# A change to a kernel

A Trainium2 kernel in Tile. Each change is traced through the code before it is run; then its result is given, and at the end why.

## The inputs

From the reference program:

~~~python
D_MODEL = 1024
BATCH = 1
SEQ = 1024
DEPTH = 2
HEAD_DIM = 64
DSW_GROUPS = ((128, 1), (512, 4), (2048, 16))
DSW_HEADS_PER_GROUP = 4
DSW_HEADS = DSW_HEADS_PER_GROUP * len(DSW_GROUPS)
SB_HEADS = D_MODEL // (4 * HEAD_DIM)
W_A = DSW_HEADS * HEAD_DIM
W_B = SB_HEADS * HEAD_DIM
OUT_A = DSW_HEADS_PER_GROUP * HEAD_DIM
OUT_B = W_B
N_IN = 3 * W_A + 3 * W_B + 2 * D_MODEL
BLOCK = 128
D_FF = 2816
CONV_WIDTH = 3
RMS_EPS = 1e-6
kernel_name = "hybrid_dilated_stickbreaking_gated_block"
_drawn_inputs = setup_inputs
def setup_inputs(seed: int = 0) -> dict:
    key = jax.random.key(seed)
    ks = jax.random.split(key, 12)
    f32 = jnp.float32
    x = jax.random.normal(ks[0], (BATCH, SEQ, D_MODEL), f32)
    norm1 = 1.0 + 0.05 * jax.random.normal(ks[1], (DEPTH, D_MODEL), f32)
    w_in = jax.random.normal(ks[2], (DEPTH, D_MODEL, N_IN), f32) * D_MODEL ** -0.5
    b_gate = 0.01 * jax.random.normal(ks[3], (DEPTH, 2 * D_MODEL), f32)
    w_br = jax.random.normal(ks[4], (DEPTH, OUT_A + OUT_B, D_MODEL), f32) * OUT_A ** -0.5
    w_o = jax.random.normal(ks[5], (DEPTH, D_MODEL, D_MODEL), f32) * D_MODEL ** -0.5
    norm2 = 1.0 + 0.05 * jax.random.normal(ks[6], (DEPTH, D_MODEL), f32)
    w_up = jax.random.normal(ks[7], (DEPTH, D_MODEL, 2 * D_FF), f32) * D_MODEL ** -0.5
    conv_w = jax.random.normal(ks[8], (DEPTH, CONV_WIDTH, D_FF), f32) * CONV_WIDTH ** -0.5
    conv_b = 0.01 * jax.random.normal(ks[9], (DEPTH, D_FF), f32)
    w_down = jax.random.normal(ks[10], (DEPTH, D_FF, D_MODEL), f32) * D_FF ** -0.5
    norm_f = 1.0 + 0.05 * jax.random.normal(ks[11], (D_MODEL,), f32)
    return {"x": x, "norm1": norm1, "w_in": w_in, "b_gate": b_gate, "w_br": w_br, "w_o": w_o,
            "norm2": norm2, "w_up": w_up, "conv_w": conv_w, "conv_b": conv_b, "w_down": w_down,
            "norm_f": norm_f}
def setup_inputs(seed=0):
    import zlib
    import numpy as np
    out = dict(_drawn_inputs(seed))
    spreads = {}
    factors = {'b_gate': 25.687, 'conv_b': 7.577}
    for name, (base, spread) in spreads.items():
        noise = np.random.default_rng([zlib.crc32(name.encode()), seed]).standard_normal(out[name].shape)
        drawn = base * np.exp(spread * noise) if base else spread * noise
        out[name] = __import__('jax').numpy.asarray(drawn.astype(out[name].dtype))
    for name, factor in factors.items():
        out[name] = (out[name] * factor).astype(out[name].dtype)
    return out
~~~

## The kernel

This version passes the check below. Parts that the changes do not touch are left out, as marked.

~~~python
import concourse.bass as bass
import concourse.tile as tile
from concourse import mybir
from concourse._compat import with_exitstack
from concourse.masks import make_identity
F32 = mybir.dt.float32
F32R = mybir.dt.float32r
I32 = mybir.dt.int32
BF16 = mybir.dt.bfloat16
AF = mybir.ActivationFunctionType
ALU = mybir.AluOpType
PSUM = bass.MemoryType.PSUM
DRAM = bass.MemoryType.DRAM
P = 128
T = 1024
D = 1024
KD = D // P
HF = 512
DFF = 2816
NF = DFF // P
W_A = 768
OFF_QA, OFF_KA, OFF_VA = 0, W_A, 2 * W_A
OFF_QB, OFF_KB, OFF_VB = 2304, 2560, 2816
OFF_G = 3072
SCALE = 0.125
FAR = 1e30
SLOPES = [2.0 ** (-8.0 * h / 12) for h in range(1, 13)]
EPS = 1e-6
GRP = 2
NRAW = 2
PT = 5
WARM = 6
RATE = (0.7, 0.85, 1.0, 0.9)
AHEAD = 200
def f32(ap):
    return ap.bitcast(F32)
@with_exitstack
def trunk_kernel(ctx, tc, x, norm1, w_in, b_gate, w_br, w_o, norm2, w_up, conv_w, conv_b, w_down, norm_f, out, depth=None, probe=None):
# ... lines 39 to 42 left out
    cp = ctx.enter_context(tc.tile_pool(name="cp", bufs=1))
    sb = ctx.enter_context(tc.tile_pool(name="sb", bufs=1))
    ps = ctx.enter_context(tc.tile_pool(name="ps", bufs=2, space=PSUM))
    dr = ctx.enter_context(tc.tile_pool(name="dr", bufs=1, space=DRAM))
    ident = cp.tile([P, P], F32, name="ident")
    make_identity(nc, ident)
    ones = cp.tile([P, 1], F32, name="ones")
    pool.memset(ones, 1.0)
    eps = cp.tile([P, 1], F32, name="eps")
    pool.memset(eps, EPS)
    zero = cp.tile([P, 1], F32, name="zero")
    pool.memset(zero, 0.0)
    mask_b = cp.tile([P, P], BF16, name="mask_b")
    base0 = cp.tile([P, 256], BF16, name="base0")
    base2 = cp.tile([P, 256], BF16, name="base2")
    def masks():
        t = [sb.tile([P, 256], F32, tag="pt", bufs=PT, name=f"msk{i}") for i in range(3)]
# ... lines 60 to 66 left out
        rem = sb.tile([P, 256], I32, tag="pt", bufs=PT, name="rem")
# ... lines 68 to 72 left out
    g1 = cp.tile([P, 1, KD], F32, name="g1")
    g2 = cp.tile([P, 1, KD], F32, name="g2")
    bg = cp.tile([P, 1, 16], F32, name="bg")
    cw = cp.tile([P, 3, NF], F32, name="cw")
    cb = cp.tile([P, 1, NF], F32, name="cb")
    def columns(dst, src, raw):
        rows = src.shape[0] * (src.shape[1] // P)
        nc.sync.dma_start(raw[:rows, :], src.rearrange("a (c p) -> (a c) p", p=P))
        yield
        pt = ps.tile([P, 512], F32, tag="t", name="pt_c")
        pe.transpose(pt[:, :rows], raw[:rows, :], ident[:rows, :rows])
        dve.tensor_copy(dst.rearrange("p a c -> p (a c)"), pt[:, :rows])
    xs = [dr.tile([P, KD, HF], F32, name=f"xs{n}") for n in range(2)]
    gs = dr.tile([KD, 2, P, 2, HF], F32, name="gs")
    dn = [dr.tile([4, T], F32, name=f"dn{i}") for i in range(2)]
    df = [dr.tile([4, T], F32, name=f"df{i}") for i in range(2)]
    def bank(tag, name):
        return ps.tile([P, 512], F32, tag=tag, name=name)
    def small(name, dtype=F32):
        return sb.tile([P, 512], dtype, tag="pt", bufs=PT, name=name)
    def big(name, dtype=F32):
        return sb.tile([P, 2, T], dtype, tag="e8", bufs=6, name=name)
    def split(hi, lo, src):
        act.copy(hi, src)
        dve.tensor_tensor(lo, src, f32(hi), ALU.subtract)
    def weights(src, cols):
        per = 512 // cols
        got = []
        src = src.rearrange("(k p) n -> p k n", p=P)
        for r in range(0, KD, per):
            raw = sb.tile([P, per, cols], F32, tag="wr", bufs=NRAW, name="w_raw")
            nc.sync.dma_start(raw, src[:, r : r + per, :])
            hi = sb.tile([P, per, cols], F32R, tag="wh", bufs=4, name="w_hi")
            lo = sb.tile([P, per, cols], F32R, tag="wl", bufs=4, name="w_lo")
            split(hi, lo, raw)
            got += [(hi[:, i, :], lo[:, i, :]) for i in range(per)]
        return got
    def product(o, pairs, first=True, last=True):
        n = len(pairs)
        quantum = 2 * 512 // o.shape[-1]
        for i, ((lh, ll), (rh, rl)) in enumerate(pairs):
            pe.matmul(o, lh, rh, start=(first and i == 0), stop=False)
            pe.matmul(o, lh, rl, start=False, stop=False)
            pe.matmul(o, ll, rh, start=False, stop=(last and i == n - 1))
            if i % quantum == quantum - 1 and i < n - 1:
                yield
    def drive(side, main, ratio, lead=0):
        due = 0.0
        for _ in range(lead):
            next(main, 0)
        for _ in side:
            due += ratio
            while due >= 1.0:
                due -= 1.0
                if next(main, 0) == 0:
                    due = -1e9
        for _ in main:
            pass
    def relay(*units, primed=False):
        if not primed:
            next(units[0])
        for i, u in enumerate(units):
            if i + 1 < len(units):
                next(units[i + 1])
            yield from u
    class Dense:
        def __init__(self):
            self.main, self.fill, self.done = [], [], set()
            self.now = self.nxt = None
            self.due = 0.0
        def choose(self):
            if self.main and self.main[0][1] <= self.done:
                name, _, gen = self.main.pop(0)
            elif self.fill:
                name, gen = None, self.fill.pop(0)
            else:
                return None
            next(gen)
            return name, gen
        def step(self):
            while True:
                if self.now is None:
                    self.now = self.nxt or self.choose()
                    if self.now is None:
                        return False
                    self.nxt = self.choose()
                if next(self.now[1], 0) != 0:
                    return True
                self.done.add(self.now[0])
                self.now = None
        def advance(self, rate):
            self.due += rate
            while self.due >= 1.0:
                self.due -= 1.0
                if not self.step():
                    self.due = 0.0
        def until(self, names):
            while not set(names) <= self.done:
                assert self.step(), (names, self.done)
        def finish(self):
            while self.step():
                pass
    def attend(dense, items):
        late = None
        for i, (name, first, rest, rate, make) in enumerate(items):
# ... lines 178 to 194 left out
            def late(f=micro[-1][1], name=name):
                f()
                dense.done.add(name)
            nxt, nmicro = [], None
            pending = items[i + 1] if i + 1 < len(items) else None
            def begin():
                nonlocal pending, nxt, nmicro
                if pending and set(pending[1]) <= dense.done:
                    nxt, nmicro = pending[4]()
                    pending = None
# ... lines 205 to 230 left out
    H = [[None, None], [None, None]]
    def h_part(n, k):
        return H[n][0][:, k, :], H[n][1][:, k, :]
    def new_h(n):
        H[n] = [
            sb.tile([P, KD, HF], F32R, tag=f"hh{n}", name=f"hh{n}"),
            sb.tile([P, KD, HF], F32R, tag=f"hl{n}", name=f"hl{n}"),
        ]
    X = [None, None]
    def new_x(n):
        X[n] = sb.tile([P, KD, HF], F32, tag=f"x{n}", name=f"x{n}")
    ACC = [None, None]
    def norm_add(n, e):
        if e == 0:
            ACC[n] = sb.tile([P, 2, HF], F32, tag="ql", bufs=2, name="nrm")
        acc, sq = ACC[n][:, 0, :], ACC[n][:, 1, :]
        act.activation(sq if e else acc, X[n][:, e, :], AF.Square)
        if e:
            pool.tensor_tensor(acc, acc, sq, ALU.add)
    def norm(n, gain):
        acc = ACC[n][:, 0, :]
        ss = sb.tile([P, 8], F32, tag="ss", bufs=2, name="ss")
        yield
        tot = bank("t", "nrm_t")
        for c in range(4):
            pe.matmul(tot[:, c : c + 1], acc[:, c * P : (c + 1) * P], ones, start=True, stop=True, skip_group_check=True)
        yield
        act.activation(ss[:, 0:4], tot[:, 0:4], AF.Sqrt, bias=eps[:, 0:1], scale=1.0 / D)
        dve.reciprocal(ss[:, 4:8], ss[:, 0:4])
        yield
        rb = bank("t", "nrm_b")
        for c in range(4):
            pe.matmul(rb[:, c * P : (c + 1) * P], ss[:, 4 + c : 5 + c].to_broadcast([P, P]), ident, start=True, stop=True, skip_group_check=True)
        yield
        new_h(n)
        for e in range(KD):
            hf = small("hf")
            dve.scalar_tensor_tensor(hf, X[n][:, e, :], gain[:, e : e + 1], rb, ALU.mult, ALU.mult)
            hi, lo = H[n][0][:, e, :], H[n][1][:, e, :]
            act.copy(hi, hf)
            (pool if e % 2 else dve).tensor_tensor(lo, hf, f32(hi), ALU.subtract)
            if e < KD - 1:
                yield
    R = {}
    def values(key, l, off, tag, tiled):
        w = weights(w_in[l][:, off : off + 256], 256)
        yield
        vt = R[key] = sb.tile([P, 8, 4, P], F32R, tag=tag, name="v_" + tag)
# ... lines 279 to 296 left out
    def view(t, tiled, n):
        if tiled:
            return t.rearrange("p (r n j) -> p n r j", r=4, n=2)[:, n, :, :]
        return t[:, n * HF : (n + 1) * HF]
    def grid(o, tiled):
        return o.rearrange("p (j r) -> p r j", r=4) if tiled else o
    def keys_half(kt, w, n, tiled):
        o = bank("ps", "k_ps")
        yield from product(o, [(w[k], h_part(n, k)) for k in range(KD)])
        og = grid(o, tiled)
        ka, kb = view(kt[:, 0, :], tiled, n), view(kt[:, 1, :], tiled, n)
        act.copy(ka[0:64], og[0:64])
        act.copy(kb[64:128], og[64:128])
        dve.tensor_tensor(ka[64:128], og[0:64], f32(ka[0:64]), ALU.subtract)
        dve.tensor_tensor(kb[0:64], og[64:128], f32(kb[64:128]), ALU.subtract)
        yield
    def queries_half(q, w, n, tiled, scale):
        qt, ql = q
        o = bank("ps", "q_ps")
        yield from product(o, [(w[k], h_part(n, k)) for k in range(KD)])
        og = grid(o, tiled)
        qa, qb, qv = (view(a, tiled, n) for a in (qt[:, 0, :], qt[:, 1, :], ql))
        for q2, src in ((qa, og[0:64]), (qb, og[64:128])):
            act.mul(q2[0:64], src, scale)
            act.mul(q2[64:128], src, scale)
        dve.scalar_tensor_tensor(qv[0:64], og[0:64], scale, f32(qa[0:64]), ALU.mult, ALU.subtract)
        dve.scalar_tensor_tensor(qv[64:128], og[64:128], scale, f32(qb[64:128]), ALU.mult, ALU.subtract)
        yield
    def keys(key, l, off, tiled):
        w = weights(w_in[l][:, off : off + P], P)
        yield
        kt = R[key] = big("kt", F32R)
        for n in range(2):
            yield from keys_half(kt, w, n, tiled)
    def queries(key, l, off, tiled, scale):
        w = weights(w_in[l][:, off : off + P], P)
        yield
        q = R[key] = (big("qt", F32R), sb.tile([P, T], F32R, tag="ql", bufs=2, name="ql"))
        for n in range(2):
            yield from queries_half(q, w, n, tiled, scale)
    def keys_queries(kk, kq, l, offk, offq, scale):
        wk = weights(w_in[l][:, offk : offk + P], P)
        wq = weights(w_in[l][:, offq : offq + P], P)
        yield
        kt = R[kk] = big("kt", F32R)
        q = R[kq] = (big("qt", F32R), sb.tile([P, T], F32R, tag="ql", bufs=2, name="ql"))
        for n in range(2):
            yield from keys_half(kt, wk, n, False)
            yield from queries_half(q, wq, n, False, scale)
    def scores(o, s, q, k, qs, ks):
        qt, ql = q
        r = slice(64 * s, 64 * s + 64)
        pe.matmul(o, qt[:, s, qs], k[:, s, ks], start=True, stop=False, skip_group_check=True)
        pe.matmul(o, ql[r, qs], k[r, s, ks], start=False, stop=True, skip_group_check=True)
    def parts(src, n, name):
        hi, lo = small(name + "h", F32R), small(name + "l", F32R)
        with tc.high_priority(offset=AHEAD):
            split(hi[:, :n], lo[:, :n], src[:, :n])
        return hi, lo
    def fold(dst, o):
        n = o.shape[-1]
        tmp = small("fold")
        with tc.high_priority(offset=AHEAD):
            act.copy(tmp[0:64, :n], o[64:128, :])
            dve.tensor_tensor(dst, o[0:64, :], tmp[0:64, :n], ALU.add)
    def stick_item(pr, s, qp):
# ... lines 363 to 367 left out
        def score(a):
            i = 2 * qp + a
            L = P * (i + 1)
            bt = rows[a] = sb.tile([P, T], F32, tag="p4", bufs=4, name="beta")
# ... lines 372 to 385 left out
        def blocks(kb):
            return [(j, a) for j in range(2) for a in range(2) if kb + j <= 2 * qp + a]
        def turn(kb):
            tp = bank("t", "sb_t")
            todo = blocks(kb)
            for c, (j, a) in enumerate(todo):
                pe.transpose(tp[:, c * P : c * P + P], rows[a][:, (kb + j) * P : (kb + j + 1) * P], ident)
            shared[kb] = parts(tp, len(todo) * P, "sb")
# ... lines 394 to 413 left out
    def near_item(pr, s):
        if s == 0:
            R["st0", pr] = sb.tile([P, 2, 2, 8], F32, tag="st0", bufs=2, name="st0")
        if "on" not in R:
            R["on"] = big("on")
        q, k, vt, on, st = R["q0", pr], R["k0", pr], R["v0"], R["on"], R["st0", pr]
        slot = 2 * pr + s
        got, shared = {}, {}
        def score(m):
            if m == 0:
                shared["bias"] = sb.tile([P, 512], F32, tag="bias", name="bias0")
                dve.tensor_scalar(shared["bias"][:, 0:256], base0, SLOPES[slot], None, ALU.mult)
            if m % 2 == 0:
                got[m // 2] = sb.tile([P, T], F32, tag="p4", bufs=4, name="p0")
# ... lines 428 to 435 left out
            for b, c, zz in todo:
                pp = got[b // 4][:, 256 * (b % 4) + c : 256 * (b % 4) + 256]
                nm = st[:, 0, s, b : b + 1]
                dve.tensor_tensor_reduce(pp, zz, shared["bias"][:, c:256], 1.0, 3e38, ALU.add, ALU.min, nm)
                act.activation(pp, pp, AF.Exp, bias=nm, scale=-1.0, accum_out=st[:, 1, s, b : b + 1])
        def turn(i, some):
            tp = bank("t", "t0")
            w = 0
            for kb, bs in some:
                for b in bs:
                    col = 256 * (b % 4) + (P if b == kb else 0)
                    pe.transpose(tp[:, w * P : (w + 1) * P], got[b // 4][:, col : col + P], ident)
                    w += 1
            shared[i] = parts(tp, w * P, "p0")
        def apply(i, some, n, first, last):
# ... lines 451 to 466 left out
            if last:
                fold(on[64 * s : 64 * s + 64, pr, n * HF : (n + 1) * HF], o)
                if s == 1 and n == 1:
                    tp = bank("t", "st0_t")
                    pe.transpose(tp[0:32, 0:P], st.rearrange("p a s b -> p (a s b)"), ident)
                    row = sb.tile([32, P], F32, tag="pt", bufs=PT, name="st0_r")
# ... lines 473 to 489 left out
    def tok_view(d):
        return d.rearrange("c (n j r) -> j c n r", n=2, r=4)
    def far_item(pr, s, r, share):
        slot = 2 * pr + s
        qk = [(R["q1", pr], R["k1", pr]), (R["q2", pr], R["k2", pr])]
        if s == 0 and r == 0:
            R["st1", pr] = sb.tile([P, 2, 2, 2, 4], F32, tag="st1", bufs=2, name="st1")
            R["ot", pr] = None
        st = R["st1", pr]
        shared = {}
        def score():
            if r == 0:
                bias = share["bias"] = sb.tile([P, 2, 256], F32, tag="bias", name="bias1")
                dve.tensor_scalar(bias[:, 0, :], base0, 4.0 * SLOPES[4 + slot], None, ALU.mult)
                dve.tensor_scalar(bias[:, 1, :], base2, 4.0 * SLOPES[8 + slot], None, ALU.mult)
            bias = share["bias"]
            pt = shared["p"] = sb.tile([P, T], F32, tag="p4", bufs=4, name="p1")
            z0, z1 = bank("s", "z10"), bank("s", "z11")
            for g, (q, k) in enumerate(qk):
                scores(z0[:, P * g : P * g + P], s, q, k, slice(256 * r, 256 * r + P), slice(256 * r, 256 * r + P))
            for g, (q, k) in enumerate(qk):
                scores(z1[:, 256 * g : 256 * g + 256], s, q, k, slice(256 * r + P, 256 * r + 256), slice(256 * r, 256 * r + 256))
            for n in range(2):
                flat = pt[:, 256:768] if n else pt[:, 0:256]
                if n:
                    zz, pp, bb = z1, flat, bias.rearrange("p g c -> p (g c)")
                else:
                    zz, pp, bb = z0[:, 0:256].rearrange("p (g c) -> p g c", g=2), flat.rearrange("p (g c) -> p g c", g=2), bias[:, :, P:256]
                nm = st[:, 0, s, n, r : r + 1]
                dve.tensor_tensor_reduce(pp, zz, bb, 1.0, 3e38, ALU.add, ALU.min, nm)
                act.activation(flat, flat, AF.Exp, bias=nm, scale=-1.0, accum_out=st[:, 1, s, n, r : r + 1])
        def turn(g):
            pt = shared["p"]
            tp = bank("t", "t1")
            pe.transpose(tp[:, 0:P], pt[:, P * g : P * g + P], ident)
            pe.transpose(tp[:, P : 2 * P], pt[:, 256 + 256 * g : 384 + 256 * g], ident)
            pe.transpose(tp[:, 2 * P : 3 * P], pt[:, 384 + 256 * g : 512 + 256 * g], ident)
            shared[g] = parts(tp, 384, "p1")
        def apply(g):
            if r % 2 == 0 and g == 0:
                share["o"] = bank("o", "o1")
            o, oc, vt = share["o"], 256 * (r % 2), R["v1" if g == 0 else "v2"]
            for p in (0, 1):
                pe.matmul(o[:, oc : oc + 256], vt[:, r, slot, :], shared[g][p][:, 0:256], start=(r % 2 == 0 and g == 0 and p == 0), stop=False, skip_group_check=True)
            for p in (0, 1):
                pe.matmul(o[:, oc + P : oc + 256], vt[:, 4 + r, slot, :], shared[g][p][:, 256:384], start=False, stop=(r % 2 == 1 and g == 1 and p == 1), skip_group_check=True)
            if r % 2 == 1 and g == 1:
                if R["ot", pr] is None:
                    R["ot", pr] = sb.tile([P, T], F32, tag="ot", name="ot")
                fold(R["ot", pr][64 * s : 64 * s + 64, 512 * (r // 2) : 512 * (r // 2) + 512], o)
                if s == 1 and r == 3:
                    join(pr)
        return [score], [(lambda g=g: turn(g), lambda g=g: apply(g)) for g in range(2)]
    def join(pr):
        st, on, ot = R["st1", pr], R["on"], R["ot", pr]
        sn = sb.tile([P, 2, 2, 2, 4], F32, tag="sn", bufs=1, name="sn")
        nc.sync.dma_start(sn.rearrange("j a s n r -> j (a s) n r"), tok_view(dn[pr]))
        nat, far_ = (t.rearrange("j a s n r -> j a (s n r)") for t in (sn, st))
        w = sb.tile([P, 6, 16], F32, tag="sw", bufs=1, name="sw")
        f = sb.tile([P, 2, 16], F32, tag="sf", bufs=1, name="sf")
        dve.tensor_tensor(w[:, 0, :], nat[:, 0, :], far_[:, 0, :], ALU.min)
        dve.tensor_tensor(w[:, 1, :], w[:, 0, :], nat[:, 0, :], ALU.subtract)
        dve.tensor_tensor(w[:, 2, :], w[:, 0, :], far_[:, 0, :], ALU.subtract)
        act.activation(w[:, 1:3, :], w[:, 1:3, :], AF.Exp)
        dve.tensor_tensor(w[:, 3, :], w[:, 1, :], nat[:, 1, :], ALU.mult)
        dve.tensor_tensor(w[:, 4, :], w[:, 2, :], far_[:, 1, :], ALU.mult)
        dve.tensor_tensor(w[:, 3, :], w[:, 3, :], w[:, 4, :], ALU.add)
        dve.reciprocal(w[:, 5, :], w[:, 3, :])
        dve.tensor_tensor(f[:, 0, :], w[:, 1, :], w[:, 5, :], ALU.mult)
        dve.tensor_tensor(f[:, 1, :], w[:, 2, :], w[:, 5, :], ALU.mult)
        nc.sync.dma_start(tok_view(df[pr]), f.rearrange("j a (s n r) -> j (a s) n r", s=2, n=2))
        fn = sb.tile([P, T], F32, tag="p4", bufs=4, name="fn")
        ft = sb.tile([P, T], F32, tag="p4", bufs=4, name="ft")
        for a, t in enumerate((fn, ft)):
            for s in range(2):
                nc.sync.dma_start(t[64 * s : 64 * s + 64, :], df[pr][2 * a + s, :].partition_broadcast(64))
        dve.tensor_tensor(on[:, pr, :], on[:, pr, :], fn, ALU.mult)
        for n in range(2):
            src = ot.rearrange("p (r n j) -> p n j r", r=4, n=2)[:, n]
            fv = ft.rearrange("p (n j r) -> p n j r", n=2, r=4)[:, n]
            dve.tensor_tensor(fv, src, fv, ALU.mult)
        dve.tensor_tensor(on[:, pr, :], on[:, pr, :], ft, ALU.add)
    def gate(l, c):
        ab, e = c % 2, c // 2
        cc = ab * KD + e
        w = weights(w_in[l][:, OFF_G + cc * P : OFF_G + (cc + 1) * P], P)
        yield
        for n in range(2):
            o = bank("ps", "g_ps")
            yield from product(o, [(w[k], h_part(n, k)) for k in range(KD)])
            t = small("gt")
            act.activation(t, o, AF.Identity, bias=bg[:, 0, cc : cc + 1])
            nc.sync.dma_start(gs[e, n, :, ab, :], t)
            yield
    def wo_chunk(l, n, e):
        w = weights(w_o[l][:, e * P : (e + 1) * P], P)
        yield
        o = bank("ps", "o_ps")
        yield from product(o, [(w[k], h_part(n, k)) for k in range(KD)])
        dve.tensor_tensor(X[n][:, e, :], X[n][:, e, :], o, ALU.add)
        norm_add(n, e)
        yield
    def residual_in():
        for n in range(2):
            for c in range(4):
                xr = sb.tile([P, T], F32, tag="ot", name="xr")
                t0 = n * HF + c * P
                nc.sync.dma_start(xr, xin[t0 : t0 + P, :])
                for e0 in (0, 4):
                    yield
                    tp = bank("ps", "x_t")
                    for e in range(4):
                        pe.transpose(tp[:, e * P : (e + 1) * P], xr[:, (e0 + e) * P : (e0 + e + 1) * P], ident)
                    act.copy(X[n][:, e0 : e0 + 4, c * P : (c + 1) * P], tp.rearrange("p (e t) -> p e t", e=4))
    def mixer(l, pending):
        R.clear()
        if l == 0:
            masks()
        vectors = setup(l)
        next(vectors)
        if l == 0:
            head = relay(values("vb", l, OFF_VB, "x0", False), keys_queries(("kb", 0), ("qb", 0), l, OFF_KB, OFF_QB, SCALE))
        else:
            head = relay(keys_queries(("kb", 0), ("qb", 0), l, OFF_KB, OFF_QB, SCALE), values("vb", l, OFF_VB, "x0", False))
        drive(pending, head, 2.0 if l == 0 else 0.7, 0 if l == 0 else 2)
        for _ in vectors:
            pass
        dense = Dense()
        dense.fill = [gate(l, c) for c in range(16)]
        def kq(name, pr, after, off, tiled, scale):
            offk, offq = (OFF_KB, OFF_QB) if name == "b" else (OFF_KA, OFF_QA)
            return [
                (None, after, keys(("k" + name, pr), l, offk + off, tiled)),
                (name + str(pr), after, queries(("q" + name, pr), l, offq + off, tiled, scale)),
            ]
        dense.main = [
            *kq("b", 1, set(), P, False, SCALE),
            ("v0", set(), values("v0", l, OFF_VA, "x1", False)),
            *kq("0", 0, {"B07s"}, 0, False, -SCALE),
            *kq("0", 1, {"B17s"}, P, False, -SCALE),
            ("v1", {"B17"}, values("v1", l, OFF_VA + 256, "x0", True)),
            *kq("1", 0, {"N01s"}, 256, True, -SCALE),
            *kq("2", 0, {"N11s"}, 512, True, -SCALE),
            ("v2", {"N11"}, values("v2", l, OFF_VA + 512, "x1", True)),
            *kq("1", 1, {"T07s"}, 256 + P, True, -SCALE),
            *kq("2", 1, {"T07s"}, 512 + P, True, -SCALE),
        ]
        items = []
        for pr in range(2):
            for i in range(8):
                needs = ["b1"] if pr else []
                items.append((f"B{pr}{i}", needs, [], RATE[0], lambda pr=pr, i=i: stick_item(pr, i // 4, i % 4)))
        for pr in range(2):
            for s in range(2):
                items.append((f"N{pr}{s}", [f"0{pr}"], ["v0"], RATE[1], lambda pr=pr, s=s: near_item(pr, s)))
        for pr in range(2):
            share = {}
            for i in range(8):
                if i % 4 == 0:
                    share = {}
                items.append((f"T{pr}{i}", [f"1{pr}", f"2{pr}"], ["v1", "v2"], RATE[2 + pr], lambda pr=pr, i=i, share=share: far_item(pr, i // 4, i % 4, share)))
        attend(dense, items)
        dense.finish()
        on, ob = R["on"], R["ob"]
        for n in range(2):
            new_x(n)
            if l:
                nc.sync.dma_start(X[n], xs[n])
        oh = {}
        for nm, src in (("b", ob), ("a", on)):
            hi, lo = big("oh_" + nm, F32R), big("ol_" + nm, F32R)
            for n in range(2):
                for c in range(2):
                    sl = slice(n * HF, (n + 1) * HF)
                    split(hi[:, c, sl], lo[:, c, sl], src[:, c, sl])
            oh[nm] = (hi, lo)
        todo = [(n, e) for n in range(2) for e in range(KD)]
        gts, wbs, late = {}, [], []
        def gate_in(i):
            if i < len(todo):
                n, e = todo[i]
                gt = gts[i] = sb.tile([P, 2, HF], F32, tag="p4", bufs=4, name="gin")
                nc.sync.dma_start(gt, gs[e, n])
                act.activation(gt, gt, AF.Sigmoid)
        def branch_in(i):
            if i < len(todo):
                e, wb = todo[i][1], big("br_w", F32R)
                for q in range(2):
                    raw = sb.tile([P, 2, 256], F32, tag="wr", bufs=NRAW, name="br_raw")
                    nc.sync.dma_start(raw, w_br[l].rearrange("(k p) n -> p k n", p=P)[:, 2 * q : 2 * q + 2, e * P : (e + 2) * P])
                    split(*(wb[:, h, 512 * q : 512 * q + 512].rearrange("p (k n) -> p k n", k=2) for h in range(2)), raw)
                wbs.append([[wb[:, h, 512 * q : 512 * q + 512].rearrange("p (k n) -> p k n", k=2) for h in range(2)] for q in range(2)])
        def merged(n, e, m):
            split(H[n][0][:, e, :], H[n][1][:, e, :], m)
        residual = residual_in() if l == 0 else iter(())
        wo = [wo_chunk(l, n, e) for n in range(2) for e in range(KD)]
        next(wo[0])
        next(residual, None)
        branch_in(0)
        for i in range(3):
            gate_in(i)
        for i, (n, e) in enumerate(todo):
            sl = slice(n * HF, (n + 1) * HF)
            if e == 0:
                new_h(n)
            if e % 2 == 0:
                wb = wbs.pop(0)
                branch_in(i + 2)
            gt = gts.pop(i)
            ec = slice((e % 2) * P, (e % 2 + 1) * P)
            for ab, nm in enumerate("ab"):
                o = bank("st"[ab], "br_ps")
                (wh, wl), (xh, xl) = wb[ab], oh[nm]
                for _ in product(o, [((wh[:, c, ec], wl[:, c, ec]), (xh[:, c, sl], xl[:, c, sl])) for c in range(2)]):
                    pass
                dve.tensor_tensor(gt[:, ab, :], gt[:, ab, :], o, ALU.mult)
            m = small("mrg")
            pool.tensor_tensor(m, gt[:, 0, :], gt[:, 1, :], ALU.add)
            late.append((n, e, m))
            if len(late) > 1:
                merged(*late.pop(0))
            gate_in(i + 3)
            next(residual, None)
        merged(*late.pop(0))
        for _ in residual:
            pass
        drive(norm(0, g2[:, 0, :]), relay(*wo, primed=True), 2.5, 36)
        return norm(1, g2[:, 0, :])
    def ffn(l, pending, final):
        G, W = {}, {}
        def conv(j, n, o, halo):
            tap = [cw[:, i, j : j + 1] for i in range(3)]
            c = small("cv")
            act.activation(c, o, AF.Identity, bias=cb[:, 0, j : j + 1], scale=tap[2])
            dve.scalar_tensor_tensor(c[:, 1:], o[:, 0 : HF - 1], tap[1], c[:, 1:], ALU.mult, ALU.add)
            dve.scalar_tensor_tensor(c[:, 2:], o[:, 0 : HF - 2], tap[0], c[:, 2:], ALU.mult, ALU.add)
            if n == 0:
                dve.tensor_copy(halo, o[:, HF - 2 : HF])
            else:
                dve.scalar_tensor_tensor(c[:, 0:1], halo[:, 1:2], tap[1], c[:, 0:1], ALU.mult, ALU.add)
                dve.scalar_tensor_tensor(c[:, 0:2], halo, tap[0], c[:, 0:2], ALU.mult, ALU.add)
            act.activation(c, c, AF.Gelu)
            return c
        def begin(j):
            G[j] = big("gt", F32R)
            return sb.tile([P, 2], F32, tag="halo", bufs=2, name="halo")
        def part(j, vv, n, w, cs, halo):
            o = bank("s" if vv else "ps", "u_ps")
            yield from product(o, [(w[k], h_part(n, k)) for k in range(KD)])
            if vv == 0:
                cs[n] = conv(j, n, o, halo)
            else:
                sl = slice(n * HF, (n + 1) * HF)
                dve.tensor_tensor(cs[n], cs[n], o, ALU.mult)
                split(G[j][:, 0, sl], G[j][:, 1, sl], cs[n])
            yield
        def up_weights(j, vv):
            return weights(w_up[l][:, vv * DFF + j * P : vv * DFF + (j + 1) * P], P)
        def up_first():
            w = [up_weights(0, 0), up_weights(0, 1)]
            yield
            halo, cs = begin(0), {}
            for n in range(2):
                for vv in range(2):
                    yield from part(0, vv, n, w[vv], cs, halo)
        def up(j, vv, cs={}):
            w = up_weights(j, vv)
            yield
            if vv == 0:
                cs["halo"] = begin(j)
            for n in range(2):
                yield from part(j, vv, n, w, cs, cs["halo"])
        def wdown(j, i):
            if i < 2:
                hi = sb.tile([P, D], F32R, tag="p4", bufs=4, name="wd_hi")
                lo = sb.tile([P, D], F32R, tag="p4", bufs=4, name="wd_lo")
            else:
                both = big("wd", F32R)
                hi, lo = both[:, 0, :], both[:, 1, :]
            for c in (slice(0, 512), slice(512, 1024)):
                raw = sb.tile([P, 512], F32, tag="wr", bufs=NRAW, name="wd_raw")
                nc.sync.dma_start(raw, w_down[l][j * P : (j + 1) * P, c])
                split(hi[:, c], lo[:, c], raw)
            W[j] = (hi, lo)
        def down(js, n, e, sub=slice(0, HF)):
            ec = slice(e * P, (e + 1) * P)
            sl = slice(n * HF + sub.start, n * HF + sub.stop)
            o = bank("t" if e % 2 else "o", "d_ps")[:, : sub.stop - sub.start]
            for _ in product(o, [((W[j][0][:, ec], W[j][1][:, ec]), (G[j][:, 0, sl], G[j][:, 1, sl])) for j in js]):
                pass
            dve.tensor_tensor(X[n][:, e, sub], X[n][:, e, sub], o, ALU.add)
        sizes = [GRP] * ((NF - 4) // GRP) + [4]
        groups, at = [], 0
        for z in sizes:
            groups.append(list(range(at, at + z)))
            at += z
        def down_all(js):
            for i, j in enumerate(js):
                wdown(j, i)
            yield
            for n in range(2):
                for e in range(KD):
                    down(js, n, e)
                    yield
        units = [up_first()]
        for gi, js in enumerate(groups):
            for i, j in enumerate(js):
                if j:
                    units += [up(j, 0), up(j, 1)]
                if i == 0 and gi:
                    units.append(down_all(groups[gi - 1]))
        drive(pending, relay(*units), 0.7, 2)
        for i, j in enumerate(groups[-1]):
            wdown(j, i)
        return final(down, groups[-1])
    def enter(l):
        def go(down, js):
            for e in range(KD):
                down(js, 0, e)
                norm_add(0, e)
            nc.sync.dma_start(xs[0], X[0])
            def second():
                for e in range(KD):
                    down(js, 1, e)
                    norm_add(1, e)
                    yield
            drive(norm(0, g1[:, 0, :]), second(), 0.7, 2)
            nc.sync.dma_start(xs[1], X[1])
            return norm(1, g1[:, 0, :])
        return go
    def leave(down, js):
        gf = sb.tile([P, D], F32, tag="ot", name="gf")
        nc.sync.dma_start(gf, norm_f.partition_broadcast(P))
        def quarter(u):
            for e in range(KD):
                down(js, u // 2, e, slice(256 * (u % 2), 256 * (u % 2) + 256))
                yield
        def store(u):
            for c in range(2):
                n, t0 = u // 2, 256 * (u % 2) + c * P
                ss = sb.tile([P, 8], F32, tag="ss", bufs=2, name="ss")
                y = sb.tile([P, 2, HF], F32, tag="ql", bufs=2, name="y")
                tps = []
                for d2 in range(2):
                    tp = bank("s" if c else "ps", "y_t")
                    for d in range(4):
                        pe.transpose(tp[:, d * P : (d + 1) * P], X[n][:, 4 * d2 + d, t0 : t0 + P], ident)
                    act.activation(y[:, d2, :], tp, AF.Square, accum_out=ss[:, d2 : d2 + 1])
                    tps.append(tp)
                    yield
                dve.tensor_tensor(ss[:, 2:3], ss[:, 0:1], ss[:, 1:2], ALU.add)
                act.activation(ss[:, 3:4], ss[:, 2:3], AF.Sqrt, bias=eps[:, 0:1], scale=1.0 / D)
                dve.reciprocal(ss[:, 4:5], ss[:, 3:4])
                for d2 in range(2):
                    dve.scalar_tensor_tensor(y[:, d2, :], tps[d2], ss[:, 4:5], gf[:, d2 * HF : (d2 + 1) * HF], ALU.mult, ALU.mult)
                nc.sync.dma_start(yout[n * HF + t0 : n * HF + t0 + P, :], y.rearrange("p a b -> p (a b)"))
        for _ in quarter(0):
            pass
        for u in range(1, 4):
            g = quarter(u)
            next(g)
            next(g)
            drive(store(u - 1), g, 1.0)
        for _ in store(3):
            pass
    def first():
        gb = sb.tile([P, T], F32, tag="ot", name="gb")
        warm = sb.tile([P, 8], F32, tag="ss", bufs=2, name="warm")
        act.activation(warm[:, 0:1], eps, AF.Sqrt)
        wp = bank("t", "warm")
        for _ in range(WARM):
            pe.matmul(wp[:, 0:P], ident, ident, start=True, stop=True)
        for n in range(2):
            new_h(n)
            for c in range(4):
                t0 = n * HF + c * P
                xr = sb.tile([P, T], F32, tag="p4", bufs=4, name="xr")
                nc.sync.dma_start(xr, xin[t0 : t0 + P, :])
                if n == 0 and c == 0:
                    nc.sync.dma_start(gb, norm1[0].partition_broadcast(P))
                sq = sb.tile([P, T], F32, tag="ql", bufs=2, name="xsq")
                ss = sb.tile([P, 8], F32, tag="ss", bufs=2, name="ss")
                act.activation(sq, xr, AF.Square, accum_out=ss[:, 0:1])
                act.activation(ss[:, 1:2], ss[:, 0:1], AF.Sqrt, bias=eps[:, 0:1], scale=1.0 / D)
                dve.reciprocal(ss[:, 2:3], ss[:, 1:2])
                for e0 in (0, 4):
                    hd = slice(e0 * P, (e0 + 4) * P)
                    dve.scalar_tensor_tensor(xr[:, hd], xr[:, hd], ss[:, 2:3], gb[:, hd], ALU.mult, ALU.mult)
                    tp = bank("s", "x_t")
                    for e in range(4):
                        pe.transpose(tp[:, e * P : (e + 1) * P], xr[:, (e0 + e) * P : (e0 + e + 1) * P], ident)
                    tv = tp.rearrange("p (e t) -> p e t", e=4)
                    hi, lo = (h[:, e0 : e0 + 4, c * P : (c + 1) * P] for h in H[n])
                    split(hi, lo, tv)
                yield
    def setup(l):
        todo = [(g2, norm2[l : l + 1]), (bg, b_gate[l : l + 1]), (cw, conv_w[l]), (cb, conv_b[l : l + 1])]
        if l + 1 < depth:
            todo.append((g1, norm1[l + 1 : l + 2]))
        raw = big("raw_c").rearrange("p a (b c) -> p (a b) c", c=P)
        todo = [columns(d, s, raw[:, i, :]) for i, (d, s) in enumerate(todo)]
        for t in todo:
            next(t)
        yield
        for t in todo:
            for _ in t:
                pass
        yield
    with tc.manual_schedule(engines={mybir.EngineType.PE}):
        pending = first()
        next(pending)
        for l in range(depth):
            pending = mixer(l, pending)
            pending = ffn(l, pending, enter(l + 1) if l + 1 < depth else leave)
_INS = ["x", "norm1", "w_in", "b_gate", "w_br", "w_o", "norm2", "w_up", "conv_w", "conv_b", "w_down", "norm_f"]
def kernel(**inputs):
# ... lines 906 to 910 left out
    for name in _INS:
        a = np.ascontiguousarray(inputs[name])
        arrays[f"in_{name}_dram"] = a
        args.append(nc.dram_tensor(f"in_{name}_dram", a.shape, mybir.dt.from_np(a.dtype), kind="ExternalInput").ap())
    args.append(nc.dram_tensor("out_0_dram", (1, T, D), F32, kind="ExternalOutput").ap())
# ... lines 916 to 920 left out
~~~

## The check

Each version is built for the chip and then run in the instruction-level simulator with its race detector on. The run must end, and the outputs must be finite and agree with the reference within bounds. A version can fail by a data race, a semaphore race, a deadlock, NaN or inf, wrong values, a read of memory that it has not written, or a refusal by the build. The simulator fills memory that was never written with NaN and refuses most reads of bytes that still belong to an earlier tile. Tile gives a tile its slot at its first write; tiles of one tag take their slots in the order in which the code first writes them, while other ready work may be reordered; a deadlock over slots is found when the kernel is built. The race detector takes semaphore waits and drains, with what follows from them, as order. Queue order serves between TensorE's matmuls and transposes, except in the row-tile case below; on another engine it does not order a compute instruction's write after an earlier compute instruction's read, whatever the distance. It also counts as data races, when nothing orders them, two engines on one PSUM bank and 32-partition quadrant, reads included; two matmuls from different row tiles of one tiling mode into one bank and quadrant; and two Pool instructions in which different Q7 cores both read or both write the same 16 partitions, the cores being counted from each operand's start partition. A wait on an engine's compute instruction covers its earlier compute instructions. Most reads of SBUF or PSUM bytes last written under another tensor's name are refused, padding included.

## Change 1, to the kernel above

~~~diff
--- before.py
+++ after.py
@@ -592,7 +592,7 @@
     def residual_in():
         for n in range(2):
             for c in range(4):
-                xr = sb.tile([P, T], F32, tag="ot", name="xr")
+                xr = sb.tile([P, T], F32, tag="ql", bufs=2, name="xr")
                 t0 = n * HF + c * P
                 nc.sync.dma_start(xr, xin[t0 : t0 + P, :])
                 for e0 in (0, 4):
@@ -702,7 +702,8 @@
                 (wh, wl), (xh, xl) = wb[ab], oh[nm]
                 for _ in product(o, [((wh[:, c, ec], wl[:, c, ec]), (xh[:, c, sl], xl[:, c, sl])) for c in range(2)]):
                     pass
-                dve.tensor_tensor(gt[:, ab, :], gt[:, ab, :], o, ALU.mult)
+                with tc.high_priority(offset=AHEAD):
+                    dve.tensor_tensor(gt[:, ab, :], gt[:, ab, :], o, ALU.mult)
             m = small("mrg")
             pool.tensor_tensor(m, gt[:, 0, :], gt[:, 1, :], ALU.add)
             late.append((n, e, m))
@@ -716,7 +717,7 @@
         drive(norm(0, g2[:, 0, :]), relay(*wo, primed=True), 2.5, 36)
         return norm(1, g2[:, 0, :])
     def ffn(l, pending, final):
-        G, W = {}, {}
+        G, W, S = {}, {}, {}
         def conv(j, n, o, halo):
             tap = [cw[:, i, j : j + 1] for i in range(3)]
             c = small("cv")
@@ -730,78 +731,185 @@
                 dve.scalar_tensor_tensor(c[:, 0:2], halo, tap[0], c[:, 0:2], ALU.mult, ALU.add)
             act.activation(c, c, AF.Gelu)
             return c
+        def gated(j, n, c, v):
+            dve.tensor_tensor(c, c, v, ALU.mult)
+            sl = slice(n * HF, (n + 1) * HF)
+            split(G[j][0][:, sl], G[j][1][:, sl], c)
         def begin(j):
-            G[j] = big("gt", F32R)
-            return sb.tile([P, 2], F32, tag="halo", bufs=2, name="halo")
+            if j < NF - 2:
+                G[j] = [sb.tile([P, T], F32R, tag="p4", bufs=4, name="g") for _ in range(2)]
+            else:
+                both = big("g", F32R)
+                G[j] = [both[:, i, :] for i in range(2)]
         def part(j, vv, n, w, cs, halo):
             o = bank("s" if vv else "ps", "u_ps")
             yield from product(o, [(w[k], h_part(n, k)) for k in range(KD)])
             if vv == 0:
                 cs[n] = conv(j, n, o, halo)
             else:
-                sl = slice(n * HF, (n + 1) * HF)
-                dve.tensor_tensor(cs[n], cs[n], o, ALU.mult)
-                split(G[j][:, 0, sl], G[j][:, 1, sl], cs[n])
+                gated(j, n, cs[n], o)
             yield
         def up_weights(j, vv):
             return weights(w_up[l][:, vv * DFF + j * P : vv * DFF + (j + 1) * P], P)
-        def up_first():
-            w = [up_weights(0, 0), up_weights(0, 1)]
-            yield
-            halo, cs = begin(0), {}
-            for n in range(2):
-                for vv in range(2):
-                    yield from part(0, vv, n, w[vv], cs, halo)
-        def up(j, vv, cs={}):
-            w = up_weights(j, vv)
-            yield
-            if vv == 0:
-                cs["halo"] = begin(j)
-            for n in range(2):
-                yield from part(j, vv, n, w, cs, cs["halo"])
-        def wdown(j, i):
-            if i < 2:
-                hi = sb.tile([P, D], F32R, tag="p4", bufs=4, name="wd_hi")
-                lo = sb.tile([P, D], F32R, tag="p4", bufs=4, name="wd_lo")
-            else:
-                both = big("wd", F32R)
-                hi, lo = both[:, 0, :], both[:, 1, :]
+        def up_plain(j, order, extra):
+            w = [up_weights(j, 0), up_weights(j, 1)]
+            yield
+            begin(j)
+            halo, cs = sb.tile([P, 2], F32, tag="halo", bufs=2, name="halo"), {}
+            for i, (vv, n) in enumerate(order):
+                also = extra.get(i, iter(()))
+                for _ in part(j, vv, n, w[vv], cs, halo):
+                    next(also, None)
+                    yield
+                for _ in also:
+                    pass
+        def half(n, k):
+            return [(H[n][0][:, 4 * k + i, :], H[n][1][:, 4 * k + i, :]) for i in range(4)]
+        def whole(dst, parts_):
+            pool.tensor_tensor(dst, f32(parts_[0]), f32(parts_[1]), ALU.add)
+        def sums_1():
+            for t in (3, 1, 2):
+                hi, lo = big("t_hi", F32R), big("t_lo", F32R)
+                S[t] = [tuple(x.rearrange("p a (b c) -> p (a b) c", c=HF)[:, i, :] for x in (hi, lo)) for i in range(4)]
+            for i in range(4):
+                p = sb.tile([P, 2, HF], F32, tag="ot", name="t_p")
+                b11, b12, b22 = p[:, 0, :], p[:, 1, :], small("t_q")
+                whole(b22, half(1, 1)[i])
+                whole(b12, half(1, 0)[i])
+                dve.tensor_tensor(b22, b22, b12, ALU.subtract)
+                split(*S[3][i], b22)
+                yield
+                whole(b11, half(0, 0)[i])
+                dve.tensor_tensor(b12, b12, b11, ALU.subtract)
+                split(*S[1][i], b12)
+                yield
+                dve.tensor_tensor(b11, b22, b11, ALU.add)
+                split(*S[2][i], b11)
+                yield
+        def sums_2():
+            S[4] = half(1, 0)
+            for i in range(4):
+                p = sb.tile([P, 2, HF], F32, tag="ot", name="t_p")
+                b21, t2 = p[:, 0, :], p[:, 1, :]
+                whole(b21, half(0, 1)[i])
+                whole(t2, S[2][i])
+                dve.tensor_tensor(b21, b21, t2, ALU.subtract)
+                split(*S[4][i], b21)
+                yield
+        def piece(src):
+            hi = sb.tile([P, 512], F32R, tag="wh", bufs=4, name="w_hi")
+            lo = sb.tile([P, 512], F32R, tag="wl", bufs=4, name="w_lo")
+            split(hi, lo, src)
+            return hi, lo
+        def seven(o, w, b, first, last):
+            for i, (rh, rl) in enumerate(b):
+                c = slice(i * P, (i + 1) * P)
+                pe.matmul(o, w[0][:, c], rh, start=(first and i == 0), stop=False, skip_group_check=True)
+                pe.matmul(o, w[0][:, c], rl, start=False, stop=False, skip_group_check=True)
+                pe.matmul(o, w[1][:, c], rh, start=False, stop=(last and i == 3), skip_group_check=True)
+                if i == 1:
+                    yield
+        def up(j):
+            def src(vv):
+                return w_up[l][:, vv * DFF + j * P : vv * DFF + (j + 1) * P].rearrange("(k p) n -> p k n", p=P)
+            ra = sb.tile([P, 2, 512], F32, tag="ql", bufs=2, name="up_a")
+            nc.sync.dma_start(ra.rearrange("p a (k n) -> p (a k) n", n=P), src(0))
+            rv = []
+            for h in range(2):
+                rv.append(sb.tile([P, 512], F32, tag="wr", bufs=NRAW, name="up_v"))
+                nc.sync.dma_start(rv[h].rearrange("p (k n) -> p k n", n=P), src(1)[:, 4 * h : 4 * h + 4, :])
+            a11, a12, a21, a22 = ra[:, 0, :], ra[:, 1, :], rv[0], rv[1]
+            w1 = piece(a11)
+            s3 = sb.tile([P, 512], F32, tag="bias", name="up_s")
+            pool.tensor_tensor(s3, a11, a21, ALU.subtract)
+            pool.tensor_tensor(a21, a21, a22, ALU.add)
+            pool.tensor_tensor(a11, a21, a11, ALU.subtract)
+            w6 = piece(a11)
+            yield
+            begin(j)
+            halo = sb.tile([P, 2], F32, tag="halo", bufs=2, name="halo")
+            c11, b1 = bank("ps", "u_c11"), bank("s", "u_p6")
+            yield from seven(c11, w1, half(0, 0), True, True)
+            u2 = small("u2")
+            act.copy(u2, c11)
+            w5 = piece(a21)
+            yield
+            yield from seven(b1, w6, S[2], True, True)
+            dve.tensor_tensor(u2, u2, b1, ALU.add)
+            w7 = piece(s3)
+            yield
+            b2, b3 = bank("ps", "u_c12"), bank("s", "u_c21")
+            yield from seven(b2, w5, S[1], True, True)
+            w2 = piece(a12)
+            yield
+            yield from seven(b3, w7, S[3], True, True)
+            c22 = small("c22")
+            dve.tensor_tensor(c22, u2, b3, ALU.add)
+            dve.tensor_tensor(c22, c22, b2, ALU.add)
+            pool.tensor_tensor(a12, a12, a11, ALU.subtract)
+            w3 = piece(a12)
+            yield
+            yield from seven(c11, w2, half(0, 1), False, True)
+            ca = conv(j, 0, c11, halo)
+            w4 = piece(a22)
+            yield
+            yield from seven(b2, w3, half(1, 1), False, True)
+            c12 = small("c12")
+            dve.tensor_tensor(c12, u2, b2, ALU.add)
+            cc = conv(j, 1, c12, halo)
+            yield
+            yield from seven(b3, w4, S[4], False, True)
+            dve.tensor_tensor(u2, u2, b3, ALU.add)
+            gated(j, 0, ca, u2)
+            gated(j, 1, cc, c22)
+            yield
+        def wdown(j):
+            both = big("wd", F32R)
+            hi, lo = both[:, 0, :], both[:, 1, :]
             for c in (slice(0, 512), slice(512, 1024)):
                 raw = sb.tile([P, 512], F32, tag="wr", bufs=NRAW, name="wd_raw")
                 nc.sync.dma_start(raw, w_down[l][j * P : (j + 1) * P, c])
                 split(hi[:, c], lo[:, c], raw)
-            W[j] = (hi, lo)
+            W[j] = [[x[:, h * 512 : (h + 1) * 512] for x in (hi, lo)] for h in range(2)]
         def down(js, n, e, sub=slice(0, HF)):
-            ec = slice(e * P, (e + 1) * P)
+            ec = slice((e % 4) * P, (e % 4 + 1) * P)
             sl = slice(n * HF + sub.start, n * HF + sub.stop)
             o = bank("t" if e % 2 else "o", "d_ps")[:, : sub.stop - sub.start]
-            for _ in product(o, [((W[j][0][:, ec], W[j][1][:, ec]), (G[j][:, 0, sl], G[j][:, 1, sl])) for j in js]):
+            pairs = []
+            for j in js:
+                wh, wl = W[j][e // 4]
+                pairs.append(((wh[:, ec], wl[:, ec]), (G[j][0][:, sl], G[j][1][:, sl])))
+            for _ in product(o, pairs):
                 pass
             dve.tensor_tensor(X[n][:, e, sub], X[n][:, e, sub], o, ALU.add)
-        sizes = [GRP] * ((NF - 4) // GRP) + [4]
-        groups, at = [], 0
-        for z in sizes:
-            groups.append(list(range(at, at + z)))
-            at += z
         def down_all(js):
-            for i, j in enumerate(js):
-                wdown(j, i)
-            yield
-            for n in range(2):
-                for e in range(KD):
-                    down(js, n, e)
-                    yield
-        units = [up_first()]
-        for gi, js in enumerate(groups):
-            for i, j in enumerate(js):
-                if j:
-                    units += [up(j, 0), up(j, 1)]
-                if i == 0 and gi:
-                    units.append(down_all(groups[gi - 1]))
+            def load(c):
+                raw = sb.tile([P, 2, 512], F32, tag="ot", name="wd_raw")
+                nc.sync.dma_start(raw, w_down[l][js[0] * P : (js[0] + 2) * P, c * 512 : (c + 1) * 512].rearrange("(j p) n -> p j n", p=P))
+                for i, j in enumerate(js):
+                    W.setdefault(j, {})[c] = piece(raw[:, i, :])
+            load(0)
+            yield
+            for c in range(2):
+                if c == 0:
+                    load(1)
+                for n in range(2):
+                    for e in range(4 * c, 4 * c + 4):
+                        down(js, n, e)
+                        yield
+        units = [
+            up_plain(0, [(0, 0), (1, 0), (0, 1), (1, 1)], {}),
+            up_plain(1, [(0, 0), (0, 1), (1, 1), (1, 0)], {0: (one := sums_1()), 1: one, 3: sums_2()}),
+        ]
+        for j in range(2, NF):
+            units.append(up(j))
+            if j % 2 == 0 and j < NF - 2:
+                units.append(down_all([j - 2, j - 1]))
         drive(pending, relay(*units), 0.7, 2)
-        for i, j in enumerate(groups[-1]):
-            wdown(j, i)
-        return final(down, groups[-1])
+        last = list(range(NF - 4, NF))
+        for j in last:
+            wdown(j)
+        return final(down, last)
     def enter(l):
         def go(down, js):
             for e in range(KD):
~~~

### Trace

1. Hunks in order.
 - `residual_in`: `xr` moves from tag "ot" to "ql" (bufs=2).
 - Mixer: the `gt` multiply goes under `high_priority`.
 - `ffn`: `S` is added. `gated` is split out. `begin` places G in "p4" pairs for j < 20 and in "e8" from 20 on.
 - `up_plain` handles j = 0 and 1. `half`, `whole`, `sums_1`, `sums_2` write S[1..3] in six "e8" tiles and S[4] over `half(1, 0)`.
 - `piece` uses "wh"/"wl" (4 each). `seven` issues 12 matmuls.
 - `up(j)` uses "ql" for `ra`, "wr" (NRAW=2) for `rv`, "bias" (one slot) for `s3`, "pt" for u2, c22, ca, c12, cc, and two banks each of "ps" and "s".
 - `wdown`, `down`, `down_all` are reshaped ("ot", "wh", "wl"). `units` are rebuilt, 22 ups in all.

2. `xr` in "ql". In layer 0 the `ql` query tiles are consumed by then, and `norm_add` takes "ql" afterwards. However, `next(wo[0])` only loads weights, so ACC tiles come after `drive(norm(0, ...))` begins, with the residual drained. This closes at `for _ in residual: pass`. The priority hunk moves one multiply and changes no operand.

3. Is the seven-product algebra right? Rows of A are gate and value, and columns are the halves of K. B blocks are `half(n, k)`.
 - `s3` = a11-a21. The in-place lines give a21 := S1 = a21+a22, a11 := S2 = S1-a11, and later a12 := a12-S2 = S4. `w1 = piece(a11)` precedes the overwrite.
 - `sums_1`: b22 := b22-b12 = T3, b12 := b12-b11 = T1, b11 := T3+b11 = T2.
 - `sums_2` gives b21-T2, which is minus T4.
 - Products: c11 = P1, then +P2. u2 = P1+P6. c22 = u2+P7+P5, read before b2 and b3 continue. c12 = u2+P5+P3. The value for n=0 is u2+P7-P4.
 All four match, and values are not the weakness.

4. Are the resumed PSUM groups sound? `seven(c11, w2, half(0, 1), False, True)` starts without `start` on a bank whose bits were set by P1. The Trainium skill states that the last-matmul flag has no effect and that a matmul without the first flag adds where the bit is set. c11, b2 take the two "ps" banks and b1, b3 the two "s" banks, so no other group clears them. The reads by ACT and DVE between are tracked on the same tile. Pool's new operands (`whole`, `a21`, `s3`, `a12`) are all SBUF, so they are legal.

5. Is `half(1, 0)` overwritten too early? `up_plain(1)` order is (0,0),(0,1),(1,1),(1,0), and `sums_2` is attached to i=3. Both n=1 products have been traced by then. `sums_1` is exhausted at i=0 by `for _ in also: pass`, so the second key finds an empty generator and S[1..3] are ready. H[1] is fully written, since pending ends during `up_plain(0)`. S[4] is only read from j=2 on. This closes at `3: sums_2()`.

6. G slots. G[0], G[1] fill four "p4" slots. G[2] must wait for `down_all([0,1])`, which follows up(2) on PE. The G[2] writes come from ACT and DVE after up(2)'s last matmul, so PE can go on to the down work and release the slots. At j=20, G needs an "e8" slot held by S; S[2] is last read by P6 of up(21), which needs one free "pt" slot for u2, and c12(20) has freed one. No cycle is found there.

7. Now the prefetch. `relay` runs `next(units[i + 1])` before `yield from u`, so the part of up(j+1) above its first yield is written before the body of up(j). Which ups are adjacent? `if j % 2 == 0 and j < NF - 2` puts `down_all` after 2, 4, ..., 18. So up(2), down_all, up(3), up(4), down_all, and up(3) is directly followed by up(4).
 - For up(2), the next unit is `down_all`. Its prime takes two "wh" tiles from "ot" raw data and leaves two slots circulating for w5..w4. up(3) is primed only after the whole body of up(2). This passes.

8. up(3) with up(4) primed. First-write order in "wh" (and "wl"): w1(3), w6(3), ..., then w1(4), w6(4), then w5(3), w7(3), w2(3), w3(3), w4(3). The question is whether w6(4) can be written before w5(3).
 - `w6 = piece(a11)` of up(4) needs `a11 = a21 - a11`, and that needs a21(4), a22(4), in "wr".
 - "wr" has NRAW = 2 slots, both held by rv(3)[0] and rv(3)[1].
 - rv(3)[0] is last read by `w5 = piece(a21)` in the body of up(3), and rv(3)[1] by `w4 = piece(a22)`.
 - w5(3) writes a "wh" tile whose turn comes after w6(4).
 So w6(4) waits for rv(4), which waits for w5(3), which waits for w6(4). The order within one tag is fixed by the code, and reordering of other ready work does not break it.

9. Does a second chain exist without "wr"? `s3` has tag "bias" with no `bufs`, and the pool has bufs=1. s3(4) waits for s3(3), last read by `w7 = piece(s3)` in up(3), again behind w6(4) in "wh". The in-place `pool.tensor_tensor(a21, a21, a22, ALU.add)` of up(4) must follow s3(4)'s read of a21, and w6(4) needs that sum. That is the same ring by another tag. Four "wh" slots do not help, as the wait is for a turn and not for space.

10. Could the prime stop before w6? The first `yield` in `up` stands after `w6 = piece(a11)`, so both pieces are inside the prime. "ql" with two slots admits ra(4), so w1(4) proceeds and w6(4) is the stuck write. up(5)/up(6) and the later odd/even pairs repeat it.

11. Weighing: the algebra, PSUM groups, S[4] overwrite and G slots close. Steps 8 and 9 give two cycles fixed by code order at the first adjacent pair of ups, on every schedule. A deadlock over slots is found at the build, before any simulated value. The forecast is a deadlock, first met when up(4)'s opening part is scheduled ahead of up(3)'s body.

Verdict before the run: it deadlocks (chance of passing: 9 in 100).

### Result

The version deadlocked.

~~~text
DeadlockException: Deadlock detected!
Tile up_a_7950 (needed by I-7951, InstDMACopy from kernel.py::816) is waiting for a slot of tag 'ql' of pool 'sb' (bufs=2); all of that tag's slots are held by up_a_7486, up_a_7642.
Tile up_v_7644 (needed by I-7645, InstDMACopy from kernel.py::820) is waiting for a slot of tag 'wr' of pool 'sb' (bufs=2); all of that tag's slots are held by up_v_7488, up_v_7490.
Tile wd_raw_7968 (needed by I-7969, InstDMACopy from kernel.py::888) is waiting for a slot of tag 'ot' of pool 'sb' (bufs=1); all of that tag's slots are held by wd_raw_7800.
If the tiles on a line above must be live at the same time, raise bufs= for their tag or give some of them another tag.
  line 1024, in kernel: with tile.TileContext(nc) as tc:
~~~

## Trying a fix

Step 8 found it. `up_v_7644`, tag `wr`, is up(4)'s; holders `up_v_7488` and `up_v_7490` are up(3)'s. The `ql` line (`up_a_7950`) and `ot` line (`wd_raw_7968`) queue behind. The prime must end before `w6`; after `w1` keeps a prefetch needing only `ra`.

~~~diff
--- before.py
+++ after.py
@@ -821,4 +821,5 @@
             a11, a12, a21, a22 = ra[:, 0, :], ra[:, 1, :], rv[0], rv[1]
             w1 = piece(a11)
+            yield
             s3 = sb.tile([P, 512], F32, tag="bias", name="up_s")
             pool.tensor_tensor(s3, a11, a21, ALU.subtract)
@@ -826,5 +827,4 @@
             pool.tensor_tensor(a11, a21, a11, ALU.subtract)
             w6 = piece(a11)
-            yield
             begin(j)
             halo = sb.tile([P, 2], F32, tag="halo", bufs=2, name="halo")
~~~

The prime now writes only w1(4) in "wh" and "wl", from ra(4) in the second "ql" slot; w6(3) to w4(3) follow without needing rv(4), and s3(4) comes after body 3. With w1(4) held, three slots still circulate; beside `down_all`, two held pieces leave two. Remaining risks are the late "e8" slots for G[20], which P6 of up(21) frees, and a race or rounding that the deadlock hid. A pass is likely. Chance of passing: 82 in 100.

The patched version passed the check.

The pass confirms that ending the prime before `w6` removes the deadlock: a cure, shown by the check and not on a chip. It gives up priming s3, the sums and w6. "The prime must end before `w6`" overstates: enough slots for "wr" and "bias" could also break both rings, space permitting. "two held pieces leave two" omits the next up's w1, which can leave one in `down_all`.

## Why change 1 failed

The rule, stated under The check, is that tiles of one tag are first written in code order. A primed write must therefore not need a release that stands behind it in its own tag. Before the change, `weights` made every "wh" and "wl" piece inside the prime, and the body of `up` wrote none. A raw tile's release thus never waited for a piece of the body.

On a chip. The build stops while the instructions are being ordered, so no program exists and nothing reaches a chip.

The trace in hindsight. Steps 7 and 8 decided it, and both hold. The "wr" edge is in the message; the "wh" edge follows from the code order, and it is not listed because the later w6 lacks its data. The tile names carry no `j`, but their numbers rise in the order in which the code makes the tiles, which fits up(3) for `up_a_7486`, up(4) for `up_a_7642` and up(5) for `up_a_7950`.

Step 9's "bias" ring is real in the code, though the message does not name it. The patched version has neither ring, as `s3`, the sums and `w6` now stand after the first `yield`.

The failing build stopped before it could test the algebra, the PSUM groups, the S[4] overwrite or step 6's "e8" slots. The patched version leaves those lines as they were and passed with them. Step 6 asks for more than the code does: P6 writes only the bank `b1` and needs no free "pt" slot for `u2`, which is joined to it by the add that follows. The deciding steps rest on printed lines.

To carry over. When a generator is primed ahead of the previous one's body, list the first writes of each shared tag in code order. Check that no primed write, nor the data it reads, needs a slot whose release waits for a later write in that write's own tag.
